# A change to a kernel

A Trainium2 kernel in raw Bass for eight cores. Each change is traced through the code before it is run; then its result is given, and at the end why.

## The inputs

From the reference program:

~~~python
D_MODEL = 2048
BATCH = 8
SEQ = 2048
DEPTH = 1
HEAD_DIM = 64
N_Q_HEADS = D_MODEL // HEAD_DIM
N_KV_HEADS = 4
GQA_GROUP = N_Q_HEADS // N_KV_HEADS
WINDOW = 128
GLA_HEADS = 4
GLA_DK = (D_MODEL // 2) // GLA_HEADS
GLA_DV = D_MODEL // GLA_HEADS
GLA_GATE_RANK = 16
GLA_GATE_NORMALIZER = 16.0
GLA_CHUNK = 64
FFN_HIDDEN = ((8 * D_MODEL // 3 + 255) // 256) * 256
RMS_EPS = 1e-6
MASK_VALUE = -1e30
IN_WIDTHS = (
    N_Q_HEADS * HEAD_DIM,
    N_KV_HEADS * HEAD_DIM,
    N_KV_HEADS * HEAD_DIM,
    GLA_HEADS * GLA_DK,
    GLA_HEADS * GLA_DK,
    GLA_HEADS * GLA_DV,
    GLA_GATE_RANK,
    GLA_HEADS * GLA_DV,
    D_MODEL,
    D_MODEL,
)
D_IN = sum(IN_WIDTHS)
kernel_name = "hybrid_swa_sink_gla_swiglu_block"
def setup_inputs(seed: int = 0) -> dict:
    key = jax.random.key(seed)
    ks = jax.random.split(key, 14)
    f32 = jnp.float32
    def normal(k, shape, scale):
        return jax.random.normal(k, shape, f32) * scale
    return {
        "x": jax.random.normal(ks[0], (BATCH, SEQ, D_MODEL), f32),
        "norm1_w": 1.0 + normal(ks[1], (DEPTH, D_MODEL), 0.02),
        "w_in": normal(ks[2], (DEPTH, D_MODEL, D_IN), D_MODEL ** -0.5),
        "gla_gate_w2": normal(ks[3], (DEPTH, GLA_GATE_RANK, GLA_HEADS * GLA_DK), GLA_GATE_RANK ** -0.5),
        "gla_gate_b": normal(ks[4], (DEPTH, GLA_HEADS * GLA_DK), 0.02),
        "attn_sinks": normal(ks[5], (DEPTH, N_Q_HEADS), 0.5),
        "gla_norm_w": 1.0 + normal(ks[6], (DEPTH, GLA_DV), 0.02),
        "w_out": normal(ks[7], (DEPTH, D_MODEL, D_MODEL), D_MODEL ** -0.5),
        "norm2_w": 1.0 + normal(ks[8], (DEPTH, D_MODEL), 0.02),
        "w_ffn_gate": normal(ks[9], (DEPTH, D_MODEL, FFN_HIDDEN), D_MODEL ** -0.5),
        "w_ffn_up": normal(ks[10], (DEPTH, D_MODEL, FFN_HIDDEN), D_MODEL ** -0.5),
        "w_ffn_down": normal(ks[11], (DEPTH, FFN_HIDDEN, D_MODEL), FFN_HIDDEN ** -0.5),
        "final_norm_w": 1.0 + normal(ks[12], (D_MODEL,), 0.02),
    }
~~~

## The kernel

This version passes the check below. Parts that the changes do not touch are left out, as marked.

~~~python
import numpy as np
import concourse.bass as bass
import concourse.mybir as mybir
from collections import deque
from concourse.bass_utils import run_bass_kernel_spmd
F32 = mybir.dt.float32
BF16 = mybir.dt.bfloat16
AF = mybir.ActivationFunctionType
ALU = mybir.AluOpType
D = 2048
T = 2048
HT = 1024
NTL = HT // 128
KC = D // 128
FF = 5632
HC = FF // 128
DIN = 12816
O_AQ, O_AK, O_AV, O_GQ, O_GK, O_GV, O_GLR, O_GR, O_GA, O_GB = (
    0, 2048, 2304, 2560, 3584, 4608, 6656, 6672, 8720, 10768)
EPS = 1e-6
NEG = -30000.0
KB = 1024
CELL = 256
RING = 4
PIECES = (15, 15, 14)
ENGS = ("pe", "act", "dve", "pool", "sp")
class Op:
    __slots__ = ("eng", "fn", "deps", "chan", "inc", "signal", "count", "is_dma", "seq")
class Sched:
    def __init__(self, nc):
        self.nc = nc
        self.streams = {e: [] for e in ENGS}
        self.last_w = {}
        self.readers = {}
        self.chan_ops = {}
        self.final_waits = []
    def op(self, eng, fn, reads=(), writes=(), dma=False, chan=None):
        o = Op()
        o.eng = eng
        o.fn = fn
        o.is_dma = dma
        o.inc = 16 if dma else 1
        o.chan = ("dma", chan) if dma else eng
        o.signal = bool(dma)
        o.count = None
        best = {}
        def add(d):
            if (not d.is_dma) and (not dma) and d.eng == eng and eng == "pe":
                return
            b = best.get(d.chan)
            if b is None or d.seq > b.seq:
                best[d.chan] = d
        for r in reads:
            w = self.last_w.get(r)
            if w is not None:
                add(w)
            if isinstance(r, tuple) and r[0] == "ps":
                for rd in self.readers.get(r, {}).values():
                    if rd.eng != eng:
                        add(rd)
        for r in writes:
            w = self.last_w.get(r)
            if w is not None:
                add(w)
            for rd in self.readers.get(r, {}).values():
                add(rd)
        o.deps = list(best.values())
        lst = self.chan_ops.setdefault(o.chan, [])
        o.seq = len(lst)
        lst.append(o)
        wset = set(writes)
        for r in wset:
            self.last_w[r] = o
            self.readers[r] = {}
        for r in reads:
            if r not in wset:
                self.readers.setdefault(r, {})[o.chan] = o
        self.streams[eng].append(o)
        return o
    def finalize_on(self, eng, ops):
        self.final_waits.append((eng, list(ops)))
    def emit(self):
# ... lines 83 to 92 left out
        for chan, ops in self.chan_ops.items():
# ... lines 94 to 100 left out
            if any_sig:
                sems[chan] = nc.alloc_semaphore(name="sm%d" % nsem)
                nsem += 1
        finals = {}
        for eng, ops in self.final_waits:
            finals.setdefault(eng, []).extend(ops)
        handles = {"pe": "tensor", "act": "scalar", "dve": "vector", "pool": "gpsimd", "sp": "sync"}
        with nc.Block() as block:
            for e in ENGS:
# ... lines 110 to 113 left out
                def body(engine, stream=stream, fin=fin):
                    known = {}
                    for o in stream:
                        for d in o.deps:
                            if known.get(d.chan, 0) >= d.count:
                                continue
                            engine.wait_ge(sems[d.chan], d.count)
                            known[d.chan] = d.count
                        ins = o.fn(engine)
                        if o.signal:
                            ins.then_inc(sems[o.chan], o.inc)
                    for d in fin:
                        if known.get(d.chan, 0) >= d.count:
                            continue
                        engine.wait_ge(sems[d.chan], d.count)
                        known[d.chan] = d.count
                block_fn = {"pe": block.tensor, "act": block.scalar, "dve": block.vector, "pool": block.gpsimd,
                            "sp": block.sync}[e]
                block_fn(body)
class Buf:
    def __init__(self, nc, name, base, off, shape, dt):
# ... lines 135 to 144 left out
        if len(shape) == 1:
            self.ap = flat
        elif len(shape) == 2:
            self.ap = flat.rearrange("p (a b) -> p a b", a=shape[0])
        else:
            self.ap = flat.rearrange("p (a b c) -> p a b c", a=shape[0], b=shape[1])
        self.end = off + n * self.es
    def k(self, r0=0, r1=None, c0=0, c1=None):
        r1 = self.rows if r1 is None else r1
        c1 = self.w if c1 is None else c1
        out = []
        for r in range(r0, r1):
            b0 = self.off + (r * self.w + c0) * self.es
            b1 = self.off + (r * self.w + c1) * self.es
            out.extend(range(b0 // CELL, (b1 + CELL - 1) // CELL))
        return out
    def f(self, c0, c1):
        b0 = self.off + c0 * self.es
        b1 = self.off + c1 * self.es
        return list(range(b0 // CELL, (b1 + CELL - 1) // CELL))
    @property
    def all(self):
        return self.f(0, self.n)
def build_nc():
    nc = bass.Bass("TRN2", target_bir_lowering=False)
    S = Sched(nc)
    def din(name, shape):
        return nc.dram_tensor(name, list(shape), F32, kind="ExternalInput").ap()
# ... lines 173 to 187 left out
    out = nc.dram_tensor("out", [T, D], F32, kind="ExternalOutput").ap()
    hd = nc.dram_tensor("hd", [T, D], F32, kind="Internal").ap()
    w2d = nc.dram_tensor("w2d", [96, 1024], BF16, kind="Internal").ap()
    sd = nc.dram_tensor("sd", [4, 128, 1024], F32, kind="Internal").ap()
# ... lines 192 to 196 left out
    TOTAL = 212736
    base = (nc.sbuf_base + 63) // 64 * 64
    cur = [0]
    seen = {}
    def alloc(name, shape, dt, at=None):
        seen[name] = seen.get(name, 0) + 1
        nm = "%s%d" % (name, seen[name])
        if at is None:
            at = cur[0]
            b = Buf(nc, nm, base, at, shape, dt)
            cur[0] = (b.end + CELL - 1) // CELL * CELL
        else:
            b = Buf(nc, nm, base, at, shape, dt)
        assert b.end <= TOTAL, (shape, at, b.end)
        return b
    identb = alloc("identb", [128], BF16)
    nw = alloc("nw", [2, KC], F32, at=256)
    sink = alloc("sink", [32], F32, at=384)
# ... lines 215 to 225 left out
    wsl = [alloc("wsl", [KC, 512], BF16) for _ in range(RING)]
    X = alloc("X", [KC, HT], BF16)
    mT = alloc("mT", [KC, HT], BF16)
    M0 = cur[0]
    MSZ = TOTAL - M0
    assert MSZ >= 75 * KB + 512, MSZ
    ffT = alloc("ffT", [HC, HT], BF16, at=mT.off)
    yX = alloc("yX", [4, D], F32, at=X.off)
    W0 = M0 + 56 * KB
    assert ffT.end <= W0
    c = M0
    kT = [alloc("kT", [HT], BF16, at=M0 + o_ * KB) for o_ in (44, 46, 36, 38)]
    vT = alloc("vT", [NTL, 256], BF16, at=c + 8 * KB)
    a_sel = alloc("a_sel", [8, 128], F32, at=c + 12 * KB)
    a_P = [alloc("a_P", [8, 128], BF16, at=c + (16 + 2 * j) * KB) for j in range(2)]
    a_q = [alloc("a_q", [4, 512], BF16, at=M0 + 40 * KB), alloc("a_q", [4, 512], BF16, at=c + 20 * KB)]
    a_sg = [alloc("a_sg", [4, 512], BF16, at=c + 32 * KB), alloc("a_sg", [4, 512], BF16, at=c + 24 * KB)]
    a_tmp = [alloc("a_tmp", [512], F32, at=c + (28 + 2 * j) * KB) for j in range(2)]
    a_pc = alloc("a_pc", [8, 128], BF16, at=c)
    a_pp = alloc("a_pp", [8, 128], BF16, at=c + 2 * KB)
    a_sm = [alloc("a_sm", [2, 8], F32, at=c + 4 * KB + 256 * j) for j in range(4)]
    a_sd = [alloc("a_sd", [5, 8], F32, at=c + 5 * KB + 256 * j) for j in range(4)]
    nsink = alloc("nsink", [32], F32, at=c + 6 * KB)
    Sst = [alloc("Sst", [2, 512], F32, at=c + 4 * KB * j) for j in range(2)]
    Sbf = [alloc("Sbf", [2, 512], BF16, at=c + 8 * KB + 2 * KB * j) for j in range(2)]
    g_v = [alloc("g_v", [512], BF16, at=c + (12 + j) * KB) for j in range(4)]
    g_rs = [alloc("g_rs", [512], BF16, at=c + (16 + j) * KB) for j in range(4)]
    g_tmp = [alloc("g_tmp", [512], F32, at=c + (20 + 2 * j) * KB) for j in range(2)]
    g_S2 = [alloc("g_S2", [512], F32, at=c + (24 + 2 * j) * KB) for j in range(2)]
    g_G = [alloc("g_G", [512], BF16, at=c + (28 + j) * KB) for j in range(2)]
    g_ktok = [alloc("g_ktok", [256], BF16, at=c + 30 * KB + 512 * j) for j in range(2)]
    g_attm = [alloc("g_attm", [128], BF16, at=c + 31 * KB + 256 * j) for j in range(2)]
    g_sc = [alloc("g_sc", [3, 2, 8], F32, at=M0 + 75 * KB + 256 * j) for j in range(2)]
    qd = alloc("qd", [2, HT], BF16, at=M0 + 40 * KB)
    ki = alloc("ki", [2, HT], BF16, at=M0 + 44 * KB)
    eg = alloc("eg", [2, 512], F32, at=M0 + 48 * KB)
    ei = alloc("ei", [2, 512], F32, at=M0 + 52 * KB)
    gm_ = alloc("gm_", [2, 512], F32, at=M0 + 56 * KB)
    gl_ = alloc("gl_", [2, 512], F32, at=M0 + 60 * KB)
    w2S = alloc("w2S", [HT], BF16, at=M0 + 64 * KB)
    glrS = alloc("glrS", [HT], BF16, at=M0 + 66 * KB)
    gst = [alloc("gst", [96], BF16, at=M0 + 68 * KB + 256 * j) for j in range(2)]
    gr = [alloc("gr", [2, 64], F32, at=M0 + 69 * KB + 512 * j) for j in range(2)]
    wt = [alloc("wt", [HT], F32, at=M0 + 48 * KB + 4 * KB * j) for j in range(2)]
    wp = [alloc("wp", [HT], BF16, at=M0 + 56 * KB + 2 * KB * j) for j in range(3)]
    gnws = alloc("gnws", [512], F32, at=M0 + 72 * KB)
    scanm = alloc("scanm", [512], BF16, at=M0 + 74 * KB)
    hboff = [48, 52, 32, 36, 40, 44, 24, 28]
    hb = [alloc("hb", [D], BF16, at=M0 + o_ * KB) for o_ in hboff]
    hsl = [alloc("hsl", [512], F32, at=W0 + 3 * KB + 2 * KB * j) for j in range(4)]
    hw = [alloc("hw", [512], F32, at=W0 + 3 * KB + 2 * KB * j) for j in range(8)]
    silu = [alloc("silu", [512], BF16, at=W0 + KB * j) for j in range(3)]
    xnr = [alloc("xnr", [D], BF16, at=W0 + 11 * KB + 4 * KB * j) for j in range(2)]
    fnw_sb = alloc("fnw_sb", [D], F32, at=W0 + 11 * KB)
    xn0 = [alloc("xn0", [D], BF16, at=M0 + 4 * KB * j) for j in range(9)]
    ps = [nc.alloc_psum_tensor("ps%d" % i, [128, 512], F32) for i in range(3)]
    psS = nc.alloc_psum_tensor("psS", [128, 4, 512], F32)
    ps += [psS[:, i, :] for i in range(4)]
    ps.append(nc.alloc_psum_tensor("ps7", [128, 512], F32))
    pools = {"m": [0, 1, 2], "s": [3, 4, 5, 6, 7]}
    pix = {"m": 0, "s": 0}
    def bank(p):
        lst = pools[p]
        b = lst[pix[p] % len(lst)]
        pix[p] += 1
        return b
    def trview(b):
        return ps[b][:, 0:256].bitcast(BF16).rearrange("p (a b) -> p a b", a=4)
    stc = [0]
    def scol():
        j = stc[0] % 64
        stc[0] += 1
        return stat.ap[:, j:j + 1], [("st", j)]
    wlist = []
    WQ = {"issued": 0, "used": 0}
    def wkeys(slot, part, nparts):
        return [("w", slot, q) for q in range(4) if q % nparts == part]
    def issue_load():
        i = WQ["issued"]
        if i >= len(wlist):
            return
        slot = i % RING
        parts = wlist[i]
        for p, (dst_fn, src) in enumerate(parts):
            S.op("pool", (lambda e, dst_fn=dst_fn, src=src, slot=slot: e.dma_start(out=dst_fn(wsl[slot].ap), in_=src)),
                 writes=wkeys(slot, p, len(parts)), dma=True, chan=("w", slot, p))
        WQ["issued"] = i + 1
    def take():
        i = WQ["used"]
        WQ["used"] = i + 1
        return i % RING
    def full(w_, src, c0, n=512):
        return [((lambda d, n=n: d[:, :, 0:n]), src[:, :, c0:c0 + n])]
    def wres(slot):
        return [("w", slot, q) for q in range(4)]
    def mm(mms, reads, writes):
        def fn(e):
            ins = None
            for (o_, l_, r_, s0, s1) in mms:
                ins = e.matmul(o_, lhsT=l_, rhs=r_, start=s0, stop=s1)
            return ins
        return S.op("pe", fn, reads=reads, writes=writes)
    def act(out_ap, in_ap, func, reads, writes, **kw):
        S.op("act", lambda e: e.activation(out=out_ap, in_=in_ap, func=func, **kw), reads=reads, writes=writes)
    def tt(eng, out_ap, a, b, op, reads, writes):
        S.op(eng, lambda e: e.tensor_tensor(out=out_ap, in0=a, in1=b, op=op), reads=reads, writes=writes)
    def stt(out_ap, a, sc, b, op0, op1, reads, writes):
        S.op("dve", lambda e: e.scalar_tensor_tensor(out=out_ap, in0=a, scalar=sc, in1=b, op0=op0, op1=op1),
             reads=reads, writes=writes)
    def ts(eng, out_ap, a, s1, s2, op0, op1, reads, writes):
        if s2 is None:
            S.op(eng, lambda e: e.tensor_scalar(out=out_ap, in0=a, scalar1=s1, scalar2=None, op0=op0), reads=reads,
                 writes=writes)
        else:
            S.op(eng, lambda e: e.tensor_scalar(out=out_ap, in0=a, scalar1=s1, scalar2=s2, op0=op0, op1=op1),
                 reads=reads, writes=writes)
    def copy(eng, out_ap, in_ap, reads, writes):
        if eng == "act":
            S.op("act", lambda e: e.copy(out=out_ap, in_=in_ap), reads=reads, writes=writes)
        else:
            S.op(eng, lambda e: e.tensor_copy(out=out_ap, in_=in_ap), reads=reads, writes=writes)
    def memset(eng, ap, v, writes):
        S.op(eng, lambda e: e.memset(ap, v), writes=writes)
    def spdma(out_ap, in_ap, reads, writes, chan):
        return S.op("sp", lambda e: e.dma_start(out=out_ap, in_=in_ap), reads=reads, writes=writes, dma=True, chan=chan)
    def rstd_pool(ss_ap, ss_k, n, f=1.0):
        t_ap, t_k = scol()
        ts("pool", t_ap, ss_ap, f / n, f * EPS, ALU.mult, ALU.add, ss_k, t_k)
        r_ap, r_k = scol()
        tt("pool", r_ap, t_ap, pconst.ap[:, 0:1], ALU.pow, t_k + ["pconst"], r_k)
        return r_ap, r_k
    chain_q = deque()
    side_q = deque()
    def step(q):
        while q:
            try:
                next(q[0])
                return
            except StopIteration:
                q.popleft()
    par = []
    def tick():
        step(chain_q)
        step(side_q)
        for gen in list(par):
            try:
                next(gen)
            except StopIteration:
                par.remove(gen)
    def drain_par():
        while par:
            for gen in list(par):
                try:
                    next(gen)
                except StopIteration:
                    par.remove(gen)
    def spaced(gen):
        for _ in gen:
            yield
            yield
    def sleep(n):
        for _ in range(n):
            yield
    def drain(q):
        while q:
            for _ in q.popleft():
                pass
    cst_tmp = alloc("cst_tmp", [4, 128], F32, at=W0)
    S.op("sp", lambda e: e.dma_start(out=nw.ap[:, 0, :], in_=n1), writes=["nw"], dma=True, chan="c0")
    S.op("sp", lambda e: e.dma_start(out=cst_tmp.ap, in_=cst), writes=cst_tmp.all, dma=True, chan="c2")
    S.op("sp", lambda e: e.dma_start(out=nw.ap[:, 1, :], in_=n2), writes=["nw2"], dma=True, chan="c1")
    S.op("sp", lambda e: e.dma_start(out=sink.ap, in_=sink_l), writes=["sink"], dma=True, chan="c3")
    copy("dve", identb.ap, cst_tmp.ap[:, 0, :], cst_tmp.all, ["identb"])
    copy("dve", tri.ap, cst_tmp.ap[:, 1, :], cst_tmp.all, ["tri"])
    copy("dve", trip.ap, cst_tmp.ap[:, 2, :], cst_tmp.all, ["trip"])
    copy("dve", triq.ap, cst_tmp.ap[:, 3, :], cst_tmp.all, ["triq"])
    memset("dve", pconst.ap[:, 0:1], -0.5, ["pconst"])
    S.op("sp", lambda e: e.dma_start(out=gbias.ap, in_=gb_d), writes=["gbias"], dma=True, chan="c4")
    S.op("sp", lambda e: e.dma_start(out=w2m.ap, in_=w2m_d), writes=["w2m"], dma=True, chan="c5")
    for half in range(2):
        wlist.append([((lambda d: d[:, :, 0:256]), w_in_v[:, :, O_AV:O_AV + 256]),
# ... lines 407 to 427 left out
    def xk(t):
        return X.k(0, KC, t * 128, (t + 1) * 128)
    XTB = [sum([xk(t) for t in range(tb * 4, tb * 4 + 4)], []) for tb in range(2)]
    def transposes(src, src_k, t, nwi, qs=(0, 1, 2, 3)):
        for q in qs:
            b = bank("s")
            tv = trview(b)
            def tr(e, q=q, tv=tv):
                ins = None
                for j in range(4):
                    k = q * 4 + j
                    ins = e.transpose(out=tv[:, j, :], in_=src[:, k * 128:(k + 1) * 128], identity=identb.ap)
                return ins
# ... lines 441 to 444 left out
    def norm1_load(half, t, buf):
        r0 = half * HT + t * 128
        S.op("pool", lambda e: e.dma_start(out=buf.ap, in_=x[r0:r0 + 128, :]), writes=buf.all, dma=True,
             chan=("xn", buf.off))
    def norm1_tile(half, t, buf):
        ss, ssk = scol()
        S.op("act", lambda e: e.activation(out=X.ap[:, :, t * 128:(t + 1) * 128],
                                           in_=buf.ap.rearrange("p (a b) -> p a b", a=KC), func=AF.Square,
                                           accum_out=ss), reads=buf.all, writes=xk(t) + ssk)
        r, rk = rstd_pool(ss, ssk, D)
        yield
        ts("dve", buf.ap, buf.ap, r, None, ALU.mult, None, buf.all + rk, buf.all)
        yield
        transposes(buf.ap, buf.all, t, 0)
        yield
    def grp_feat(slot, c0, m, tb, evac):
        b = bank("m")
        mm([(ps[b][0:m, :], wsl[slot].ap[:, k, c0:c0 + m], X.ap[:, k, tb * 512:(tb + 1) * 512], k == 0, k == KC - 1)
            for k in range(KC)], wres(slot) + XTB[tb], [("ps", b)])
        evac(b)
    def grp_tok(slot, c0, n, t, evac):
        b = bank("m")
        mm([(ps[b][:, 0:n], X.ap[:, k, t * 128:(t + 1) * 128], wsl[slot].ap[:, k, c0:c0 + n], k == 0, k == KC - 1)
            for k in range(KC)], wres(slot) + xk(t), [("ps", b)])
        evac(b)
    def glr_tr(t):
        yield
        b = bank("s")
        st_ = gst[t % 2]
        S.op("pe", lambda e: e.transpose(out=trview(b)[0:96, 0, :], in_=st_.ap, identity=identb.ap),
             reads=st_.all + ["identb"], writes=[("ps", b)])
        copy("act", glrS.ap[0:96, t * 128:(t + 1) * 128], trview(b)[0:96, 0, :], [("ps", b)],
             glrS.f(t * 128, (t + 1) * 128))
        yield
# ... lines 479 to 498 left out
    def kv_stage(half, tb, vslot, slot):
        for t in range(tb * 4, tb * 4 + 4):
            def evv(b, t=t):
# ... lines 502 to 509 left out
                tt("dve", r_.ap[:, 1, 0:16], r_.ap[:, 0, 0:16], st_.ap[:, 48:64], ALU.subtract, r_.all + st_.all,
                   r_.all)
                copy("dve", st_.ap[:, 80:96], r_.ap[:, 1, 0:16], r_.all, st_.all)
                par.append(glr_tr(t))
            grp_tok(vslot, 0, 272, t, evv)
            tick()
        for kp in range(2):
            def evk(b, kp=kp):
                for a in range(2):
                    for dst in range(2):
                        kk = kp * 2 + a
                        copy("act" if dst else "dve",
                             kT[kk].ap[dst * 64:dst * 64 + 64, tb * 512:(tb + 1) * 512],
                             ps[b][a * 64:a * 64 + 64, :], [("ps", b)], kT[kk].f(tb * 512, (tb + 1) * 512))
            grp_feat(slot, kp * 128, 128, tb, evk)
            tick()
    def proj_unit(u, slots, half):
        kvh, tb = u
        st_ = (kvh * 2 + tb) % 2
        aq, asg = a_q[st_], a_sg[st_]
        for pr in range(4):
            def evq(b, pr=pr):
                copy("act", aq.ap[:, pr, :], ps[b][:, :], [("ps", b)], aq.k(pr, pr + 1))
            grp_feat(slots[0], pr * 128, 128, tb, evq)
            if pr == 3 and tb == 1:
                issue_load()
            tick()
        for pr in range(4):
            def evg(b, pr=pr):
                tmp = a_tmp[pr % 2]
                act(tmp.ap, ps[b][:, :], AF.Tanh, [("ps", b)], tmp.all, scale=0.5)
                ts("pool", asg.ap[:, pr, :], tmp.ap, 0.5, 0.5, ALU.mult, ALU.add, tmp.all, asg.k(pr, pr + 1))
            grp_feat(slots[1], pr * 128, 128, tb, evg)
            if pr == 3 and tb == 1:
# ... lines 544 to 547 left out
    def vap(kvh, gblk):
        if gblk < 0:
            return vprev.ap[:, kvh, :], vprev.all
        return vT.ap[:, gblk, kvh * 64:(kvh + 1) * 64], vT.k(gblk, gblk + 1)
    SB = [("ps", 3 + i) for i in range(4)]
    sview = psS[:, :, :].rearrange("p b (c k) -> p (b c) k", c=2)
    def att_blocks(half):
        blocks = [(kvh, tb, n) for kvh in range(4) for tb in range(2) for n in range(4)]
        def scores(i):
# ... lines 557 to 562 left out
            for pr in range(4):
                for hf in range(2):
# ... lines 565 to 568 left out
                    if gb > 0:
                        l.append((o[:, c0:c0 + 256], q, kT[kvh].ap[hs, (gb - 1) * 128:(gb + 1) * 128], True, True))
                    else:
                        if not first:
                            l.append((o[:, c0:c0 + 128], q, kprev.ap[hs, kvh, :], True, True))
                        l.append((o[:, c0 + 128:c0 + 256], q, kT[kvh].ap[hs, 0:128], True, True))
            if gb > 0:
                rd += kT[kvh].f((gb - 1) * 128, (gb + 1) * 128)
            else:
                rd += kT[kvh].f(0, 128) + kprev.all
            mm(l, rd, SB)
            if first:
                S.op("act", lambda e: e.activation(out=a_sel.ap, in_=sview[:, :, 128:256], func=AF.Copy, scale=0.0,
# ... lines 582 to 592 left out
            sd_ = a_sd[i % 4]
            tt("dve", sd_.ap[:, 0, :], sink.ap[:, kvh * 8:(kvh + 1) * 8], sm.ap[:, 1, :], ALU.add, ["sink"] + sm.all,
               sd_.all)
        def exps(i):
            sm, sd_ = a_sm[i % 4], a_sd[i % 4]
            P = a_P[i % 2]
            for h in range(8):
                act(P.ap[:, h, :], a_sel.ap[:, h, :], AF.Exp, a_sel.k(h, h + 1) + sm.all, P.k(h, h + 1), scale=0.125,
                    bias=sm.ap[:, 1, h:h + 1])
            act(sd_.ap[:, 1, :], sd_.ap[:, 0, :], AF.Exp, sd_.all, sd_.all)
        def sums(i):
            sd_, P = a_sd[i % 4], a_P[i % 2]
            S.op("dve", lambda e: e.tensor_reduce(out=sd_.ap[:, 2, :], in_=P.ap, axis=mybir.AxisListType.X,
                                                  op=ALU.add), reads=P.all, writes=sd_.all)
            tt("dve", sd_.ap[:, 3, :], sd_.ap[:, 2, :], sd_.ap[:, 1, :], ALU.add, sd_.all, sd_.all)
            S.op("dve", lambda e: e.reciprocal(out=sd_.ap[:, 4, :], in_=sd_.ap[:, 3, :]), reads=sd_.all,
                 writes=sd_.all)
            tt("pool", P.ap, P.ap, sd_.ap[:, 4, :].unsqueeze(2).to_broadcast([128, 8, 128]), ALU.mult, P.all + sd_.all,
               P.all)
        tp = ps[7][:, :].bitcast(BF16).rearrange("p (a b) -> p a b", a=8)
        def trans(i):
            kvh, tb, n = blocks[i]
            P = a_P[i % 2]
            def tr(e):
                ins = None
                for h in range(8):
                    ins = e.transpose(out=tp[:, h, :], in_=P.ap[:, h, :], identity=identb.ap)
                return ins
            S.op("pe", tr, reads=P.all + ["identb"], writes=[("ps", 7)])
            tt("dve", a_pc.ap, tp, tri.ap.unsqueeze(1).to_broadcast([128, 8, 128]), ALU.mult, [("ps", 7), "tri"],
               a_pc.all)
            if half * NTL + tb * 4 + n > 0:
                tt("dve", a_pp.ap, tp, trip.ap.unsqueeze(1).to_broadcast([128, 8, 128]), ALU.mult,
                   [("ps", 7), "trip"], a_pp.all)
        def pv(i):
            kvh, tb, n = blocks[i]
            gb = tb * 4 + n
            kbs = ([(gb - 1, a_pp)] if half * NTL + gb > 0 else []) + [(gb, a_pc)]
            l, rd = [], []
            for j, (blk, pt) in enumerate(kbs):
                va, vk = vap(kvh, blk)
                rd += vk + pt.all
                for hf in range(2):
                    l.append((ps[7][hf * 64:hf * 64 + 64, :], va, pt.ap[:, hf * 4:hf * 4 + 4, :], j == 0,
                              j == len(kbs) - 1))
            mm(l, rd, [("ps", 7)])
            t_ = gb * 128
            asg = a_sg[tb]
            tt("dve", mT.ap[:, kvh * 4:(kvh + 1) * 4, t_:t_ + 128], ps[7][:, :].rearrange("p (a b) -> p a b", a=4),
               asg.ap[:, :, n * 128:(n + 1) * 128], ALU.mult, [("ps", 7)] + asg.k(0, 4, n * 128, (n + 1) * 128),
               mT.k(kvh * 4, kvh * 4 + 4, t_, t_ + 128))
        N = len(blocks)
        for i in range(N + 2):
            if 0 <= i - 2:
                trans(i - 2)
            if 0 <= i - 1 < N:
                sums(i - 1)
            if i < N:
                scores(i)
            yield
            if i < N:
                exps(i)
            if 0 <= i - 2:
                pv(i - 2)
            yield
    gbank = ["s"]
    def gates_pre(h, tb):
        for dk in range(2):
            b = bank(gbank[0])
            mm([(ps[b][:, :], w2S.ap[0:96, h * 256 + dk * 128:h * 256 + (dk + 1) * 128],
                 glrS.ap[0:96, tb * 512:(tb + 1) * 512], True, True)], w2S.all + glrS.f(tb * 512, (tb + 1) * 512),
               [("ps", b)])
            bc = gbias.ap[:, h * 2 + dk:h * 2 + dk + 1]
            ts("dve", gm_.ap[:, dk, :], ps[b][:, :], bc, 0.0, ALU.add, ALU.min, [("ps", b), "gbias"],
               gm_.k(dk, dk + 1))
            act(gl_.ap[:, dk, :], ps[b][:, :], AF.Abs, [("ps", b), "gbias"], gl_.k(dk, dk + 1), bias=bc)
            yield
        act(gl_.flat, gl_.flat, AF.Exp, gl_.all, gl_.all, scale=-1.0)
        act(gl_.flat, gl_.flat, AF.Ln, gl_.all, gl_.all, bias=1.0)
        yield
        tt("dve", gm_.flat, gm_.flat, gl_.flat, ALU.subtract, gm_.all + gl_.all, gm_.all)
        for dk in range(2):
            S.op("dve", lambda e, dk=dk: e.tensor_tensor_scan(out=gl_.ap[:, dk, :], data0=scanm.ap,
                                                              data1=gm_.ap[:, dk, :], initial=0.0, op0=ALU.mult,
                                                              op1=ALU.add),
                 reads=scanm.all + gm_.k(dk, dk + 1), writes=gl_.k(dk, dk + 1))
        yield
        gv = gl_.flat.rearrange("p (a b) -> p a b", a=8)
        mid = gv[:, :, 63:64].to_broadcast([128, 8, 128])
        tt("dve", gm_.flat.rearrange("p (a b) -> p a b", a=8), gv, mid, ALU.subtract, gl_.all, gm_.all)
        yield
    def gates_fin(h, tb):
        sc = g_sc[h % 2]
        act(eg.flat, gm_.flat, AF.Exp, gm_.all, eg.all, scale=1.0 / 16)
        act(ei.flat, gm_.flat, AF.Exp, gm_.all, ei.all, scale=-1.0 / 16)
        for j, (src, col) in enumerate(((gl_, 127), (gm_, 127), (gl_, 63))):
            v = src.flat.rearrange("p (a b c) -> p a b c", a=2, b=4)[:, :, :, col]
            act(sc.ap[:, j, :, tb * 4:(tb + 1) * 4], v, AF.Exp, src.all, [("gsc", h % 2, j, tb)], scale=1.0 / 16)
    def gates_side(h):
        for _ in gates_pre(h, 0):
            yield
        gates_fin(h, 0)
        yield
        for _ in gates_pre(h, 1):
            yield
    def s_init(half, h):
        st_ = Sst[h % 2]
        if half == 0:
            memset("pool", st_.flat, 0.0, st_.all)
        else:
            spdma(st_.flat, sd[h], [("sd", h)], st_.all, ("sl", h % 2))
    def chain_pair(half, h, t0):
        st_, sb_ = Sst[h % 2], Sbf[h % 2]
        sc = g_sc[h % 2]
        def c1(t):
            tb = t // 4
            cs = slice(t * 128, (t + 1) * 128)
            qk = qd.k(0, 2, t * 128, (t + 1) * 128)
            kk = ki.k(0, 2, t * 128, (t + 1) * 128)
            if half * NTL + t > 0:
                for dk in range(2):
                    act(sb_.ap[:, dk, :], st_.ap[:, dk, :], AF.Copy, st_.k(dk, dk + 1) + [("gsc", h % 2, 2, tb)],
                        sb_.k(dk, dk + 1), scale=sc.ap[:, 2, dk, t:t + 1])
            for dk in range(2):
                s2 = g_S2[dk]
                ts("pool", s2.ap, st_.ap[:, dk, :], sc.ap[:, 0, dk, t:t + 1], None, ALU.mult, None,
                   st_.k(dk, dk + 1) + [("gsc", h % 2, 0, tb)], s2.all)
            b = bank("s")
            mm([(ps[b][:, 0:128], ki.ap[:, dk, cs], qd.ap[:, dk, cs], dk == 0, dk == 1) for dk in range(2)], qk + kk,
               [("ps", b)])
            am = g_attm[t % 2]
            tt("dve", am.ap, ps[b][:, 0:128], tri.ap, ALU.mult, [("ps", b), "tri"], am.all)
            b2 = bank("s")
            tv = trview(b2)
            def tr(e):
                ins = None
                for dk in range(2):
                    ins = e.transpose(out=tv[:, dk, :], in_=ki.ap[:, dk, cs], identity=identb.ap)
                return ins
            S.op("pe", tr, reads=kk + ["identb"], writes=[("ps", b2)])
            kt = g_ktok[t % 2]
            copy("act", kt.ap, tv[:, 0:2, :].rearrange("p a b -> p (a b)"), [("ps", b2)], kt.all)
        def c2(t):
            tb = t // 4
            cs = slice(t * 128, (t + 1) * 128)
            am, kt, v = g_attm[t % 2], g_ktok[t % 2], g_v[t % 4]
            bo = bank("s")
            first = half * NTL + t == 0
            l = [(ps[bo][:, :], am.ap, v.ap, True, first)]
            rd = am.all + v.all
            if not first:
                for dk in range(2):
                    l.append((ps[bo][:, :], qd.ap[:, dk, cs], sb_.ap[:, dk, :], False, dk == 1))
                rd = rd + qd.k(0, 2, t * 128, (t + 1) * 128) + sb_.all
            mm(l, rd, [("ps", bo)])
            G = g_G[t % 2]
            ss, ssk = scol()
            S.op("act", lambda e: e.activation(out=G.ap, in_=ps[bo][:, :], func=AF.Square, accum_out=ss),
                 reads=[("ps", bo)], writes=G.all + ssk)
            r, rk = rstd_pool(ss, ssk, 512, 16.0)
            bus = []
            for dk in range(2):
                bu = bank("s")
                bus.append(bu)
                mm([(ps[bu][:, :], kt.ap[:, dk * 128:(dk + 1) * 128], v.ap, True, True)], kt.all + v.all, [("ps", bu)])
                s2 = g_S2[dk]
                stt(st_.ap[:, dk, :], ps[bu][:, :], sc.ap[:, 1, dk, t:t + 1], s2.ap, ALU.mult, ALU.add,
                    [("ps", bu), ("gsc", h % 2, 1, tb)] + s2.all, st_.k(dk, dk + 1))
            rs = g_rs[t % 4]
            stt(G.ap, ps[bo][:, :], r, rs.ap, ALU.mult, ALU.mult, [("ps", bo)] + rk + rs.all, G.all)
        def c3(t):
            G = g_G[t % 2]
            b = bank("s")
            tv = trview(b)
            def tr(e):
                ins = None
                for j in range(4):
                    ins = e.transpose(out=tv[:, j, :], in_=G.ap[:, j * 128:(j + 1) * 128], identity=identb.ap)
                return ins
            S.op("pe", tr, reads=G.all + ["identb"], writes=[("ps", b)])
            mk_ = mT.k(h * 4, h * 4 + 4, t * 128, (t + 1) * 128)
            mv = mT.ap[:, h * 4:(h + 1) * 4, t * 128:(t + 1) * 128]
            tt("dve", mv, tv, mv, ALU.add, [("ps", b)] + mk_, mk_)
        a, b_ = t0, t0 + 1
        c1(a)
        yield
        c2(a)
        yield
        c1(b_)
        yield
        c2(b_)
        yield
        c3(a)
        yield
        c3(b_)
        if t0 == NTL - 2 and half == 0 and h < 3:
            spdma(sd[h], st_.flat, st_.all, [("sd", h)], ("ss", h % 2))
        yield
    def gla_head(half, h):
        slot = take()
        for tb in range(2):
            for dk in range(2):
                def evq(b, dk=dk, tb=tb):
                    stt(qd.ap[:, dk, tb * 512:(tb + 1) * 512], ps[b][:, :], 1.0 / 16, eg.ap[:, dk, :], ALU.mult,
                        ALU.mult, [("ps", b)] + eg.k(dk, dk + 1), qd.k(dk, dk + 1, tb * 512, (tb + 1) * 512))
                grp_feat(slot, dk * 128, 128, tb, evq)
                tick()
            for dk in range(2):
                def evk(b, dk=dk, tb=tb):
                    tt("dve", ki.ap[:, dk, tb * 512:(tb + 1) * 512], ps[b][:, :], ei.ap[:, dk, :], ALU.mult,
                       [("ps", b)] + ei.k(dk, dk + 1), ki.k(dk, dk + 1, tb * 512, (tb + 1) * 512))
                grp_feat(slot, 256 + dk * 128, 128, tb, evk)
                if tb == 1 and dk == 1:
                    issue_load()
                tick()
            if tb == 0:
                gates_fin(h, 1)
        def settle():
            drain(chain_q)
            gbank[0] = "s"
            if h == 0 and half == 0:
                copy("pool", vprev.ap, vT.ap[:, NTL - 1, :].rearrange("p (a b) -> p a b", a=4), vT.k(NTL - 1, NTL),
                     vprev.all)
            if h + 1 < 4:
                side_q.append(gates_side(h + 1))
            s_init(half, h)
        if h > 0:
            settle()
        sv, sr, sb2 = take(), take(), take()
        for p in range(4):
            if p > 0:
                chain_q.append(chain_pair(half, h, 2 * p - 2))
            for t in (2 * p, 2 * p + 1):
                def evv(b, t=t):
                    copy("act", g_v[t % 4].ap, ps[b][:, :], [("ps", b)], g_v[t % 4].all)
                grp_tok(sv, 0, 512, t, evv)
                if t == NTL - 1:
                    issue_load()
                tick()
                if h == 0 and t == 1:
                    settle()
            for t in (2 * p, 2 * p + 1):
                def evr(b, t=t):
                    tmp = g_tmp[t % 2]
                    rs = g_rs[t % 4]
                    act(tmp.ap, ps[b][:, :], AF.Tanh, [("ps", b)], tmp.all, scale=0.5)
                    stt(rs.ap, tmp.ap, 1.0, ps[b][:, :], ALU.add, ALU.mult, tmp.all + [("ps", b)], rs.all)
                grp_tok(sr, 0, 512, t, evr)
                if t == NTL - 1:
                    issue_load()
                tick()
            for t in (2 * p, 2 * p + 1):
                def evb(b, t=t):
                    tmp = g_tmp[t % 2]
                    rs = g_rs[t % 4]
                    act(tmp.ap, ps[b][:, :], AF.Tanh, [("ps", b)], tmp.all, scale=0.5)
                    stt(rs.ap, tmp.ap, 1.0, rs.ap, ALU.add, ALU.mult, tmp.all + rs.all, rs.all)
                    tt("pool", rs.ap, rs.ap, gnws.ap, ALU.mult, rs.all + gnws.all, rs.all)
                grp_tok(sb2, 0, 512, t, evb)
                if t == NTL - 1:
                    issue_load()
                tick()
            drain(chain_q)
        drain(side_q)
        chain_q.append(chain_pair(half, h, NTL - 2))
    def hview(half, t, g):
        r0 = half * HT + t * 128
        return hd[r0:r0 + 128, g * 512:(g + 1) * 512]
    def norm2_tile(t):
        s_, sk_ = scol()
        S.op("dve", lambda e: e.tensor_reduce(out=s_, in_=ssb.ap[:, t * 4:t * 4 + 4], axis=mybir.AxisListType.X,
                                              op=ALU.add),
             reads=[("ss", t, g) for g in range(4)], writes=sk_)
        r, rk = rstd_pool(s_, sk_, D)
        yield
        ts("dve", hb[t].ap, hb[t].ap, r, None, ALU.mult, None, hb[t].all + rk, hb[t].all)
        yield
        transposes(hb[t].ap, hb[t].all, t, 1, (0, 1))
        yield
        transposes(hb[t].ap, hb[t].all, t, 1, (2, 3))
        yield
    def wout_stage(half):
        seq = [(g, t) for g in range(4) for t in range(NTL)]
        slots = {}
        def xload(i):
            if i >= len(seq):
                return
            g, t = seq[i]
            r0 = half * HT + t * 128
            spdma(hw[i % 8].ap, x[r0:r0 + 128, g * 512:(g + 1) * 512], [], hw[i % 8].all, ("hl", i % 8))
        def hstore(i):
            if i < 0:
                return
            g, t = seq[i]
            spdma(hview(half, t, g), hw[i % 8].ap, hw[i % 8].all, [("h", half, t, g)], ("hs", i % 8))
        for i in range(6):
            xload(i)
        slot = None
        for i, (g, t) in enumerate(seq):
            if t == 0:
                slot = take()
            if g == 0 and t == 6:
                drain(chain_q)
            b = bank("m")
            mm([(ps[b][:, :], mT.ap[:, k, t * 128:(t + 1) * 128], wsl[slot].ap[:, k, :], k == 0, k == KC - 1)
                for k in range(KC)], wres(slot) + mT.k(0, KC, t * 128, (t + 1) * 128), [("ps", b)])
            if t == NTL - 1:
                issue_load()
            if i >= 2:
                xload(i + 4)
            hs = hw[i % 8]
            tt("dve", hs.ap, ps[b][:, :], hs.ap, ALU.add, [("ps", b)] + hs.all, hs.all)
            hstore(i - 1)
            hk = hb[t].f(g * 512, (g + 1) * 512)
            ssc = ssb.ap[:, t * 4 + g:t * 4 + g + 1]
            S.op("act", lambda e, hs=hs, t=t, g=g, ssc=ssc: e.activation(
                out=hb[t].ap[:, g * 512:(g + 1) * 512], in_=hs.ap, func=AF.Square, accum_out=ssc),
                reads=hs.all, writes=hk + [("ss", t, g)])
            copy("act", hb[t].ap[:, g * 512:(g + 1) * 512], hs.ap, hs.all, hk)
            tick()
            if g == 3:
                par.append(norm2_tile(t))
        hstore(len(seq) - 1)
        if half == 0:
            spdma(sd[3], Sst[1].flat, Sst[1].all, [("sd", 3)], ("ss", 1))
    def ffn_gu(half):
        n = [0]
        sls = [take(), take()]
        order = [(j, sub, 0) for j in range(2) for sub in range(2)]
        order += [(j, sub, 1) for j in range(2) for sub in range(2)]
        order += [(j, sub, tb) for j in range(2, HC // 2) for sub in range(2) for tb in range(2)]
        for j, sub, tb in order:
            if (j, sub, tb) == (0, 0, 1):
                drain_par()
            if (j, sub, tb) == (2, 0, 0) and half == 1:
                load_fnw()
                for t in range(NTL):
                    side_q.append(final_tile(t))
            if (sub, tb) == (0, 0) and j >= 2:
                sls.append(take())
            slot = sls[j]
            hc = j * 2 + sub
            bg = bank("m")
            mm([(ps[bg][:, :], wsl[slot].ap[:, k, sub * 128:(sub + 1) * 128],
                 X.ap[:, k, tb * 512:(tb + 1) * 512], k == 0, k == KC - 1) for k in range(KC)],
               wres(slot) + XTB[tb], [("ps", bg)])
# ... lines 939 to 941 left out
            tick()
            bu = bank("m")
            mm([(ps[bu][:, :], wsl[slot].ap[:, k, 256 + sub * 128:256 + (sub + 1) * 128],
                 X.ap[:, k, tb * 512:(tb + 1) * 512], k == 0, k == KC - 1) for k in range(KC)],
               wres(slot) + XTB[tb], [("ps", bu)])
            tt("dve", ffT.ap[:, hc, tb * 512:(tb + 1) * 512], ps[bu][:, :], sl.ap, ALU.mult,
               [("ps", bu)] + sl.all, ffT.k(hc, hc + 1, tb * 512, (tb + 1) * 512))
            if (sub, tb) == (1, 1):
                issue_load()
            tick()
    out_dmas = []
    def final_rstd(half, t):
        s_, sk_ = scol()
        S.op("dve", lambda e: e.tensor_reduce(out=s_, in_=ssb.ap[:, 32 + t * 4:32 + t * 4 + 4],
                                              axis=mybir.AxisListType.X, op=ALU.add),
             reads=[("ssy", t, g) for g in range(4)], writes=sk_)
        return rstd_pool(s_, sk_, D)
    def final_stt(dst, dk_, r, rk, g):
        stt(dst, dst, r, fnw_sb.ap[:, g * 512:(g + 1) * 512], ALU.mult, ALU.mult,
            dk_ + rk + fnw_sb.f(g * 512, (g + 1) * 512), dk_)
    def final_store(half, t, g, src, sk_, chan):
        r0 = half * HT + t * 128
        out_dmas.append(spdma(out[r0:r0 + 128, g * 512:(g + 1) * 512], src, sk_, [("out", half, t, g)], chan))
    def final_tile(t):
        r, rk = final_rstd(0, t)
# ... lines 967 to 978 left out
    def tail_loads(t):
        for g in range(3):
            q = (3 * t + g) % 8
            spdma(tail_ring[q].ap, hview(1, t, g), [("h", 1, t, g)], tail_ring[q].all, ("tl", q))
    def tail_final(t, hslot):
        r, rk = final_rstd(1, t)
        yield
        for g in range(4):
            if t >= 4:
                src, sk_ = yX.ap[:, t - 4, g * 512:(g + 1) * 512], yX.k(t - 4, t - 3, g * 512, (g + 1) * 512)
                ch = ("yo", t, g)
            elif g == 3:
                src, sk_, ch = hsl[hslot].ap, hsl[hslot].all, ("hs", hslot)
            else:
# ... lines 993 to 999 left out
    def load_fnw():
        spdma(fnw_sb.ap, fnw, [], fnw_sb.all, "fnw")
    def down_evac(half, t, g, b, j):
# ... lines 1003 to 1007 left out
        else:
            dst, dk_ = hs.ap, hs.all
        tt("dve", dst, ps[b][:, :], hs.ap, ALU.add, [("ps", b)] + hs.all, dk_)
        jk = silu[t % 3]
        ssc = ssb.ap[:, 32 + t * 4 + g:32 + t * 4 + g + 1]
# ... lines 1013 to 1016 left out
    def norm1_one(t):
# ... lines 1018 to 1026 left out
        for _ in sleep(2):
            yield
        ts("dve", buf.ap, buf.ap, r, None, ALU.mult, None, buf.all + rk, buf.all)
        for _ in sleep(2):
            yield
# ... lines 1032 to 1034 left out
    def norm1_col(t0):
        for _ in sleep(8 * t0):
            yield
        for t in range(t0, NTL, 2):
            for _ in norm1_one(t):
                yield
    def down_stage(half):
        pools["m"], pools["s"] = [0, 1, 2, 3, 4], [5, 6, 7]
        seq = [(g, t) for g in range(4) for t in range(NTL)]
        def hload(i):
            if i < len(seq):
                g, t = seq[i]
                spdma(hsl[i % 4].ap, hview(half, t, g), [("h", half, t, g)], hsl[i % 4].all, ("hl", i % 4))
# ... lines 1048 to 1051 left out
        def part(p, t, b, slot):
            np_, k0 = PIECES[p], offs[p]
            mm([(ps[b][:, :], ffT.ap[:, k0 + q, t * 128:(t + 1) * 128], wsl[slot].ap[:, q, :],
                 (p == 0 and q == 0), (p == np3 - 1 and q == np_ - 1)) for q in range(np_)],
               wres(slot) + ffT.k(k0, k0 + np_, t * 128, (t + 1) * 128), [("ps", b)])
# ... lines 1057 to 1111 left out
            def n1b():
                for t in range(4, 8):
                    for _ in norm1_tile(0, t, xn0[t]):
                        yield
# ... lines 1116 to 1150 left out
def _consts():
    j = np.arange(128)[:, None]
    i = np.arange(128)[None, :]
    cst = np.zeros((128, 4, 128), np.float32)
    cst[:, 0, :] = np.eye(128, dtype=np.float32)
    cst[:, 1, :] = np.where(j <= i, 1.0, 0.0)
    cst[:, 2, :] = np.where(j > i, 1.0, 0.0)
    cst[:, 3, :] = np.where(i <= j, 1.0, 0.0)
    return cst
def _w2m():
    m = np.zeros((128, 4), np.float32)
    for blk, piece in enumerate((0, 1, 2, 0, 1, 0)):
        m[blk * 16:(blk + 1) * 16, piece] = 1.0
    return m
def _col_layout(v):
    return np.ascontiguousarray(np.asarray(v, np.float32).reshape(KC, 128).T)
def make_in_maps(inputs, ncores=8):
# ... lines 1168 to 1173 left out
    shared = {
# ... lines 1175 to 1184 left out
        "w2r": np.ascontiguousarray(np.tile(f(inputs["gla_gate_w2"])[0], (6, 1))),
# ... lines 1186 to 1195 left out
def kernel(**inputs):
    nc = build_nc()
    in_maps = make_in_maps(inputs, 8)
    res = run_bass_kernel_spmd(nc, in_maps, core_ids=list(range(8)))
    return np.stack([np.asarray(r["out"], dtype=np.float32) for r in res.results], axis=0)
~~~

## The check

Each version is built for the chip and then run in the instruction-level simulator with its race detector on. The run must end, and the outputs must be finite and agree with the reference within bounds. A version can fail by a data race, a semaphore race, a deadlock, NaN or inf, wrong values, a read of memory that it has not written, or a refusal by the build. The simulator fills memory that was never written with NaN and refuses most reads of bytes that still belong to an earlier tile.

## Change 1, to the kernel above

~~~diff
--- before.py
+++ after.py
@@ -253,7 +253,7 @@
     g_tmp = [alloc("g_tmp", [512], F32, at=c + (20 + 2 * j) * KB) for j in range(2)]
     g_S2 = [alloc("g_S2", [512], F32, at=c + (24 + 2 * j) * KB) for j in range(2)]
     g_G = [alloc("g_G", [512], BF16, at=c + (28 + j) * KB) for j in range(2)]
-    g_ktok = [alloc("g_ktok", [256], BF16, at=c + 30 * KB + 512 * j) for j in range(2)]
+    g_ktok = alloc("g_ktok", [NTL, 256], BF16, at=c + 68 * KB)
     g_attm = [alloc("g_attm", [128], BF16, at=c + 31 * KB + 256 * j) for j in range(2)]
     g_sc = [alloc("g_sc", [3, 2, 8], F32, at=M0 + 75 * KB + 256 * j) for j in range(2)]
     qd = alloc("qd", [2, HT], BF16, at=M0 + 40 * KB)
@@ -656,6 +656,13 @@
                 pv(i - 2)
             yield
     gbank = ["s"]
+    late = []
+    def flush():
+        while late:
+            late.pop(0)()
+    def xbar(out_ap, in_ap, reads, writes, chan):
+        S.op("sp", lambda e: e.dma_start_transpose(out=out_ap, in_=in_ap), reads=reads, writes=writes, dma=True,
+             chan=("xb",) + chan)
     def gates_pre(h, tb):
         for dk in range(2):
             b = bank(gbank[0])
@@ -722,20 +729,10 @@
                [("ps", b)])
             am = g_attm[t % 2]
             tt("dve", am.ap, ps[b][:, 0:128], tri.ap, ALU.mult, [("ps", b), "tri"], am.all)
-            b2 = bank("s")
-            tv = trview(b2)
-            def tr(e):
-                ins = None
-                for dk in range(2):
-                    ins = e.transpose(out=tv[:, dk, :], in_=ki.ap[:, dk, cs], identity=identb.ap)
-                return ins
-            S.op("pe", tr, reads=kk + ["identb"], writes=[("ps", b2)])
-            kt = g_ktok[t % 2]
-            copy("act", kt.ap, tv[:, 0:2, :].rearrange("p a b -> p (a b)"), [("ps", b2)], kt.all)
         def c2(t):
             tb = t // 4
             cs = slice(t * 128, (t + 1) * 128)
-            am, kt, v = g_attm[t % 2], g_ktok[t % 2], g_v[t % 4]
+            am, v = g_attm[t % 2], g_v[t % 4]
             bo = bank("s")
             first = half * NTL + t == 0
             l = [(ps[bo][:, :], am.ap, v.ap, True, first)]
@@ -754,27 +751,22 @@
             for dk in range(2):
                 bu = bank("s")
                 bus.append(bu)
-                mm([(ps[bu][:, :], kt.ap[:, dk * 128:(dk + 1) * 128], v.ap, True, True)], kt.all + v.all, [("ps", bu)])
+                mm([(ps[bu][:, :], g_ktok.ap[:, t, dk * 128:(dk + 1) * 128], v.ap, True, True)],
+                   g_ktok.k(t, t + 1, dk * 128, (dk + 1) * 128) + v.all, [("ps", bu)])
                 s2 = g_S2[dk]
                 stt(st_.ap[:, dk, :], ps[bu][:, :], sc.ap[:, 1, dk, t:t + 1], s2.ap, ALU.mult, ALU.add,
                     [("ps", bu), ("gsc", h % 2, 1, tb)] + s2.all, st_.k(dk, dk + 1))
             rs = g_rs[t % 4]
             stt(G.ap, ps[bo][:, :], r, rs.ap, ALU.mult, ALU.mult, [("ps", bo)] + rk + rs.all, G.all)
+            xbar(rs.ap.rearrange("p (a b) -> p a b", a=4), G.ap, G.all, rs.all, ("G", t % 4))
         def c3(t):
-            G = g_G[t % 2]
-            b = bank("s")
-            tv = trview(b)
-            def tr(e):
-                ins = None
-                for j in range(4):
-                    ins = e.transpose(out=tv[:, j, :], in_=G.ap[:, j * 128:(j + 1) * 128], identity=identb.ap)
-                return ins
-            S.op("pe", tr, reads=G.all + ["identb"], writes=[("ps", b)])
+            gt = g_rs[t % 4]
             mk_ = mT.k(h * 4, h * 4 + 4, t * 128, (t + 1) * 128)
             mv = mT.ap[:, h * 4:(h + 1) * 4, t * 128:(t + 1) * 128]
-            tt("dve", mv, tv, mv, ALU.add, [("ps", b)] + mk_, mk_)
+            tt("dve", mv, gt.ap.rearrange("p (a b) -> p a b", a=4), mv, ALU.add, gt.all + mk_, mk_)
         a, b_ = t0, t0 + 1
         c1(a)
+        flush()
         yield
         c2(a)
         yield
@@ -784,7 +776,7 @@
         yield
         c3(a)
         yield
-        c3(b_)
+        late.append(lambda: c3(b_))
         if t0 == NTL - 2 and half == 0 and h < 3:
             spdma(sd[h], st_.flat, st_.all, [("sd", h)], ("ss", h % 2))
         yield
@@ -802,6 +794,9 @@
                     tt("dve", ki.ap[:, dk, tb * 512:(tb + 1) * 512], ps[b][:, :], ei.ap[:, dk, :], ALU.mult,
                        [("ps", b)] + ei.k(dk, dk + 1), ki.k(dk, dk + 1, tb * 512, (tb + 1) * 512))
                 grp_feat(slot, 256 + dk * 128, 128, tb, evk)
+                xbar(g_ktok.ap[:, tb * 4:tb * 4 + 4, dk * 128:(dk + 1) * 128], ki.ap[:, dk, tb * 512:(tb + 1) * 512],
+                     ki.k(dk, dk + 1, tb * 512, (tb + 1) * 512),
+                     g_ktok.k(tb * 4, tb * 4 + 4, dk * 128, (dk + 1) * 128), ("k", tb, dk))
                 if tb == 1 and dk == 1:
                     issue_load()
                 tick()
@@ -893,12 +888,16 @@
                 slot = take()
             if g == 0 and t == 6:
                 drain(chain_q)
+                flush()
             b = bank("m")
             mm([(ps[b][:, :], mT.ap[:, k, t * 128:(t + 1) * 128], wsl[slot].ap[:, k, :], k == 0, k == KC - 1)
                 for k in range(KC)], wres(slot) + mT.k(0, KC, t * 128, (t + 1) * 128), [("ps", b)])
             if t == NTL - 1:
                 issue_load()
-            if i >= 2:
+            if i == 4:
+                for q in (6, 7, 8):
+                    xload(q)
+            elif i > 4:
                 xload(i + 4)
             hs = hw[i % 8]
             tt("dve", hs.ap, ps[b][:, :], hs.ap, ALU.add, [("ps", b)] + hs.all, hs.all)
~~~

### Trace

1. Hunks, in order.
   - `g_ktok`: from two `[256]` tiles at c+30 KB to one `[8, 256]` BF16 tile at M0+68 KB, 4096 bytes.
   - New `late` list, `flush()`, and `xbar()`, an SP `dma_start_transpose` on channel `("xb",...)`.
   - c1: the PE transpose of `ki`, its "s" bank and the ACT copy are removed.
   - c2: the state matmul reads `g_ktok.ap[:, t, ...]`; an xbar sends G into `g_rs[t % 4]`.
   - c3: no PE transpose; DVE adds `g_rs` to mT.
   - chain_pair: `flush()` follows c1(a); c3(b_) goes to `late`.
   - gla_head: an xbar of `ki` into `g_ktok` per (tb, dk).
   - wout_stage: `flush()` at i=6; xload 6, 7 and 8 are all issued at i=4.

2. Placement. Row t of `g_ktok` covers M0+68 KB+512t, so the tile ends at 72 KB, where `gnws` starts. `MSZ >= 75 * KB + 512` bounds it. `gst` (68 to 68.5 KB) and `gr` (69 to 70 KB) lie beneath it. `glr_tr` reads `gst` in the kv stage, before the head code, and both names use the same cell keys, so the first xbar waits for those readers. `hw` already covered these bytes (`hw[4]` 67–69, `hw[5]` 69–71), so `gst` already had to be rewritten in each half. `w2_split` is left out and cannot be checked. The old `g_ktok` tiles at c+30 KB have no reader left.

3. Does the transpose give the layout that each reader wants? For `ki` the input is [128 features, 512 tokens] and the output is `g_ktok.ap[:, tb*4:tb*4+4, dk*128:...]`, [128, 4, 128]. The blocked transpose out[p,a,b] = in[b, a*128+p] puts token a*128+p on partition p of row tb*4+a, with feature b in the column. The matmul uses lhsT [token, feature], the same values that the removed PE pair built. For G the input is [token, 512] and the output is [feature, a, token], the form that `tv[:, j, :]` had. Both calls rest on the same blocked reading. The Trainium skill's DMA page asks for a 2-byte dtype, a partition count that is a multiple of 16, an SBUF destination, 32-byte alignment and an SP or ACT queue. BF16, 128 partitions, 256-byte cells over a 64-byte aligned base, and `"sp"` meet those. The page does not spell out the 3-D form of the output, so some builder risk stays.

4. Can two transposes corrupt each other? The skill's DMA page warns about transposes in different descriptor streams. Every xbar is issued with `S.op("sp", ...)`; the Pool DMAs are plain or casting loads. There is one stream, so the hazard does not arise.

5. Semaphores. There are eight new channels: ("k",tb,dk) four times and ("G",t%4) four times. Can two DMAs of one channel be in flight? The k channel's next use writes the same `g_ktok` cells, so its `last_w` is the previous xbar unless later writes of those cells, themselves ordered after it, replaced it. One dk half is exactly 256 bytes, one cell, so halves do not alias. For G, after xbar(t), c3 on DVE reads `rs`, then evr's stt writes `rs` after waiting for the xbar, then Pool writes `rs`, and xbar(t+4) waits for Pool. The chain is closed, and each wait is for the channel's full multiple of 16.

6. Data edges around the G xbar. `stt(G.ap, ..., rs.ap, ...)` reads rs on DVE and writes G. The xbar reads `G.all` and writes `rs.all`, so it waits for that DVE op and for the Pool write of rs. The next G write, `AF.Square` of c2(t+2), finds the xbar among G's readers under its own channel and waits. c3 reads `gt.all`, whose last writer is the xbar. Issue order on SP is not relied on anywhere.

7. Is `g_ktok` overwritten while the old head still needs it? At the end of head h, chain_pair(h, 6) is queued. In head h+1, tb=0: tick 1 records c1(6), tick 2 c2(6) reading row 6, then xbar(0,0) writes rows 0–3, tick 3 is c1(7), xbar(0,1) writes rows 0–3, and tick 4 is c2(7) reading row 7. Rows 4–7 are written only in tb=1, after these. Rows 6 and 7 survive. For the new head, c2(0) is recorded at p=1, after all four xbars.

8. Does the late c3 read its `g_rs` before reuse? Each p has six ticks: c1(a)+flush, c2(a), c1(b), c2(b), c3(a), append. For pair 0 during p=1, c3(1) becomes late. In p=2, the first tick falls in the sv loop and flushes c3(1), reading `g_rs[1]`; evr(4) and evr(5) write `g_rs[0]` and `g_rs[1]` afterwards. Middle case: c3(5) is late after p=3 and is flushed at tick 1 of the next head's q phase, before evr(1) there. Last case: c3(7) of head h is late through the next head's p=0, which writes only `g_rs[0]` and `[1]`. At p=1 the first tick flushes it, before evr(3) writes `g_rs[3]`. The lambda closes over its own generator's h and b_, so it updates the right mT rows. `late` holds at most one entry, since each chain flushes at its start.

9. wout_stage. After head 3 the chain starts at the tick of i=0: c1(6) and flush of c3(5); i=1: c2(6); i=2: c1(7); i=3: c2(7); i=4: c3(6); i=5: append. At i=6, drain and `flush()` record c3(7) before the matmul of t=6. The matmul of t=5 at i=5 sees c3(5), that of t=6 sees c3(6), and that of t=7 sees c3(7).

10. The hw loads there. xload(0..5) put `hw[4]` over rows 0–1 and `hw[5]` over rows 2–5; only rows 6 and 7 are still wanted. `hw[6]` (71–73 KB) covers rows 6–7. The old schedule would load it at i=2, before c2(7) was recorded; the new one loads it at i=4, after the i=3 tick, so it waits for the PE read. Indices: 0–5, then 6, 7, 8 at i=4, then 9 at i=5 and on; none is missed. `hw[0]` for index 8 needs hstore(0), recorded at i=1; `hw[1]` for 9 needs hstore(1), recorded at i=2. Both precede.

11. Other reuse in wout. `hb[4]` at 40 KB overlays qd at i=4, after c2(7). `hb[5]` at 44 KB overlays ki at i=5, after c1(7). `hb[6]` and `hb[7]` cover S2 and G from i=6, after the drain, and the pending xbar read of G is keyed.

12. Banks. Fewer `bank("s")` calls shift the rotation, but each user takes a bank and records its uses within one step. In c2, bo, bu0 and bu1 are three consecutive banks of five, so bo survives until the G stt. `("ps", b)` keys order the rest.

13. Deadlock. All dependencies point to ops recorded earlier, and each stream keeps recording order. An SP transpose that waits for DVE delays later loads, yet no cycle can form. The race detector sees completion waits for each new access.

14. Weighing. The riskiest new access is `hw[6]` over `g_ktok` rows 6–7, closed by `if i == 4:` coming after the tick that records c2(7). Next is the late read of `g_rs[3]`, closed by the flush at p=1. What remains is whether the builder takes the 3-D output form of `dma_start_transpose` as step 3 assumes. No ordering fault was found, and the forecast is that the version passes.

Verdict before the run: it passes the check (chance of passing: 77 in 100).

### Result

The version passed the check. It also gave the right result on a Trainium2 chip.

## Why change 1 passed

A near version read memory that it had not written, or went out of bounds:

~~~text
RuntimeError: Attempt to read data for sbuf tensor g_ktok1_107 (id: 70) accessed memory that's potentially conflicting with
  - hw7_149 (line 143, 
~~~

From that version to this one:

~~~diff
--- before.py
+++ after.py
@@ -895,6 +895,9 @@
             if t == NTL - 1:
                 issue_load()
-            if i >= 3:
-                xload(i + 3)
+            if i == 4:
+                for q in (6, 7, 8):
+                    xload(q)
+            elif i > 4:
+                xload(i + 4)
             hs = hw[i % 8]
             tt("dve", hs.ap, ps[b][:, :], hs.ap, ALU.add, [("ps", b)] + hs.all, hs.all)
~~~

The easiest place to break is `hw[6]`. `g_ktok` fills M0+68 KB to 72 KB. `hw[j]` starts at M0+59 KB+2j KB, so `hw[6]` fills 71 to 73 KB and covers rows 6 and 7. After head 3 the last pair is still pending, and the ticks record c1(6), c2(6), c1(7) and c2(7) at i=0, 1, 2 and 3. Each `xload` stands before the `tick()` of its iteration.

In the near version, `if i >= 3: xload(i + 3)` issues index 6 at i=3, before that tick records the row 7 read. The scheduler adds dependencies only on ops already recorded, so the read is placed after a load that takes its bytes. The message names this pair: `g_ktok1` read against `hw7`, the seventh `hw` allocation, which is `hw[6]`.

Here `if i == 4:` with `for q in (6, 7, 8)` puts the load after c2(7) is recorded. Its cells then carry a reader, and the load waits for it. Indices 9 and up follow by `xload(i + 4)`, so none is skipped. The deciding rule comes from the code: `S.op` keys cells in recording order.

The trace in hindsight. The forecast was right. Step 10 decided it, using the tick order of step 9: it placed `hw[6]` over rows 6 and 7 and found the load after c2(7) is recorded. The near version's message confirms that hazard. Step 3's open doubt, whether the builder takes the 3-D output of `dma_start_transpose` and whether the blocked layout is the one both readers need, rested on an assumption; the simulator and chip results settle it. Step 2 left `w2_split` unchecked because its lines are left out; the pass shows no conflict there. The single SP transpose stream of step 4 agrees with the DMA page, and the chip gave the right result.

To carry over. When a buffer moves under prefetch slots in a scheduler that tracks only recorded ops, check that each overlapping load is recorded after the last deferred read of the old bytes, counting ticks by hand.
